# A change to a kernel

A Trainium2 kernel in raw Bass. Each change is traced through the code before it is run; then its result is given, and at the end why.

## The inputs

From the reference program:

~~~python
D_MODEL = 1024
BATCH = 1
SEQ = 512
DEPTH = 1
CHUNK = 64
D_CONV = 1024
CONV_WIDTH = 3
HEAD_DIM = 64
N_HEADS = 16
D_ATT = N_HEADS * HEAD_DIM
Q_BLOCK = 128
N_GROUPS = 4
EXPERTS_PER_GROUP = 8
N_EXPERTS = N_GROUPS * EXPERTS_PER_GROUP
TOP_K = 2
D_EXPERT = 512
MOE_BLOCK = 256
EPS = 1e-6
SPLITS = (D_CONV, D_CONV, D_CONV, D_ATT, D_ATT, D_ATT, N_HEADS, D_MODEL, D_MODEL)
D_IN_PROJ = sum(SPLITS)
DEPTH_2 = 2
RMS_EPS = 1e-6
M_HEADS = 4
M_HEAD_DIM = D_MODEL // 4
M_WIDTH = M_HEADS * M_HEAD_DIM
CONV_K = 4
P_GROUPS = 4
P_WINDOWS = (2, 4, 8, 16)
P_GROUP_DIM = D_MODEL // 4
P_WIDTH = P_GROUPS * P_GROUP_DIM
A_IN = 3 * M_WIDTH + 2 * M_HEADS + 2 * P_WIDTH
A_OUT_IN = M_WIDTH + P_WIDTH
C_HEADS = 8
QK_NOPE = 128
QK_ROPE = 64
QK_HEAD = QK_NOPE + QK_ROPE
V_HEAD = 128
Q_LORA = 384
KV_LORA = 256
C_WIDTH = C_HEADS * V_HEAD
C_IN = Q_LORA + KV_LORA + QK_ROPE + C_WIDTH
ROPE_THETA = 10000.0
N_A = (DEPTH_2 + 1) // 2
N_C = DEPTH_2 // 2
_drawn_inputs = setup_inputs
def setup_inputs(seed=0):
    out = dict(first_inputs(seed))
    for name, value in second_inputs(seed + 1).items():
        if name != "x":
            out[name + "_2"] = value
    return out
def setup_inputs(seed=0):
    import zlib
    import numpy as np
    out = dict(_drawn_inputs(seed))
    spreads = {}
    factors = {'conv_b': 3.604,
     'a_norm_g_2': 2.745,
     'a_conv_b_2': 4.515,
     'a_head_norm_g_2': 7.774,
     'a_skip_2': 8.0,
     'c_norm_g_2': 8.0,
     'c_q_norm_g_2': 8.0,
     'c_kv_norm_g_2': 8.0,
     'c_qn_g_2': 8.0,
     'c_kn_g_2': 8.0}
    for name, (base, spread) in spreads.items():
        noise = np.random.default_rng([zlib.crc32(name.encode()), seed]).standard_normal(out[name].shape)
        drawn = base * np.exp(spread * noise) if base else spread * noise
        out[name] = __import__('jax').numpy.asarray(drawn.astype(out[name].dtype))
    for name, factor in factors.items():
        out[name] = (out[name] * factor).astype(out[name].dtype)
    return out
~~~

## The kernel

This version passes the check below. Parts that the changes do not touch are left out, as marked.

~~~python
from contextlib import ExitStack
import numpy as np
import concourse.bass as bass
from concourse import mybir
F32 = mybir.dt.float32
F32R = mybir.dt.float32r
BF16 = mybir.dt.bfloat16
I32 = mybir.dt.int32
ALU = mybir.AluOpType
ACT = mybir.ActivationFunctionType
AX_X = mybir.AxisListType.X
P = 128
SEQ = 512
D = 1024
TT = SEQ // P
KC = D // P
# ... lines 17 to 25 left out
TOPK = 2
OVF = SEQ * TOPK // CAP - 1
# ... lines 28 to 36 left out
CIN = (QL + KVL + ROPE) // 2
HALF = ROPE // 2
LAST_KEYS = 10
C_SCALE = QKH ** -0.5
LO = 32
BASE = 16512
# ... lines 43 to 48 stand in the diff
C_ID, C_UP, C_ONE, C_CAUSAL, C_CAUSALT, C_BLOCK, C_IOTA, C_INVF, C_RCNT, C_BACK, C_ROW, C_SPARE, C_END = (
    0, 128, 256, 384, 512, 640, 768, 832, 864, 928, 936, 944, 945)
VECS = ["norm_mix_g", "conv_w0", "conv_w1", "conv_w2", "conv_b", "norm_ffn_g", "a_norm_g", "a_conv_w0",
        "a_conv_w1", "a_conv_w2", "a_conv_w3", "a_conv_b", "a_head_norm_g", "a_skip", "a_pool_scale", "c_norm_g"]
V_QN = len(VECS) * KC
V_KVN = V_QN + QL // P
# ... lines 55 to 62 left out
def constants():
# ... lines 64 to 73 left out
    rows = np.arange(TOPK)[:, None] * SEQ + np.arange(TT)[None, :] * P
    c[:, C_ROW:C_SPARE] = rows.reshape(-1)[None, :] + r[:, None] + 1
    c[:, C_SPARE] = TOPK * SEQ + r + 1
# ... lines 77 to 84 left out
def head_steps():
    n, steps, before = H1 * TT, [], ("qk", 0)
    after = {("qk", j): ("qk", j + 1) if j == 6 else ("gatt", j // 2) if j % 2 else ("v1", (j + 1) // 2) for j in range(1, 7)}
    after |= {("v1", s): ("qk", 2 * s + 1) for s in range(4)} | {("gatt", s): ("qk", 2 * s + 2) for s in range(3)}
    after |= {("qk", 6): ("v1", 3), ("v1", 3): ("qk", 7), ("qk", 7): ("gatt", 3), ("gatt", 3): ("att_out", 0)}
    for w in range(KC):
# ... lines 91 to 103 left out
        weight = [1 if key[0] == "v1" else 2 for key, _ in groups]
        place = [(sum(weight[:k + 1]) * len(items) - 1) // sum(weight) for k in range(len(groups))]
        for e, item in enumerate(items):
# ... lines 107 to 109 left out
            for key, _ in here:
# ... lines 111 to 124 left out
def outputs_in_order():
    o = [("hT", 0, j) for j in range(KC)]
# ... lines 127 to 130 left out
    for i, _, done, _, pt, out in head_steps():
# ... lines 132 to 136 left out
    o += [("h2T", 1, TT - 1), ("logits", 0), ("ranks", 0), ("table", 0), ("table", 1)]
    o += [("hT", 1, j) for j in range(KC)] + [("xm", j) for j in range(KC)]
# ... lines 139 to 164 left out
def banks_of(order):
    beside = {key for _, _, done, _, _, _ in head_steps() for key in done}
    used, place, turn, dense = [0] * 8, {}, 0, 0
    for key in order:
# ... lines 169 to 186 left out
        elif key[0] == "logits":
# ... lines 188 to 197 left out
def build_kernel(nc, t):
    with ExitStack() as ctx:
# ... lines 200 to 202 left out
            return at(name, list(shape), dt, A0 + i * BIG + extra)
        sems = {}
        def sem(name):
            if name not in sems:
                sems[name] = ctx.enter_context(nc.semaphore(name))
            return sems[name]
# ... lines 209 to 214 stand in the diff
        place = [MISC]
        def misc(name, shape, dt):
            size = int(np.prod(shape[1:])) * (2 if dt == BF16 else 4)
            x = at(name, shape, dt, place[0])
            place[0] += -(-size // 32) * 32
# ... lines 220 to 238 left out
        tok_w = misc("tok_w", [P, 2, TT], F32)
# ... lines 240 to 250 left out
        def temp(name, i, shape=(P, 512), dt=F32, extra=0):
            return at(name, list(shape), dt, T0 + i * 2048 + extra)
        ident = const[:, C_ID:C_UP]
        def vcol(name, j):
            i = VECS.index(name) * KC + j
            return vec[:, i:i + 1]
        x_tok = big("x_tok", 2, shape=(P, TT, D))
        hT_hi = [big("h1T_hi", 0, F32R), big("h2T_hi", 0, F32R), big("h3T_hi", 4, F32R)]
# ... lines 259 to 269 left out
        x1_tok = big("x1_tok", 6, shape=(P, TT, D))
# ... lines 271 to 290 left out
        junk2 = big("junk2", 5, shape=(P, D))
# ... lines 292 to 296 left out
        xT = temp("xT", 4, (P, KC, CAP))
        sg, hx = temp("sg", 6, (P, FC, CAP)), temp("hx", 6, (P, FC, CAP), extra=1024)
        hxs = temp("hxs", 7, (P, FC, 2 * CAP), F32R)
        y_low = temp("y_low", 8, (CAP, D))
        hxs_last = temp("hxs_last", 0, (P, FC, 2 * CAP), F32R)
        down_hi_last = big("down_hi_last", 3, F32R, (P, FC, D))
# ... lines 303 to 308 stand in the diff
        les2 = temp("les2", 2, (P, TT, EPG), extra=256)
        cand = temp("cand", 2, (P, TT, EPG), extra=512)
        one1 = temp("one1", 2, (P, TT, EPG), extra=768)
        one2 = temp("one2", 2, (P, TT, EPG), extra=1024)
        one_g = temp("one_g", 2, (P, TT, NG), extra=1280)
        cand_g = temp("cand_g", 2, (P, TT, NG), extra=1408)
        eg = temp("eg", 2, (P, TT, NG), extra=1536)
        wide = temp("wide", 3, (P, TT, NG, EPG))
        hot = temp("hot", 4, (P, TOPK, TT, NG, EPG))
        hots = temp("hots", 5, (P, TT, NG, EPG), BF16)
        novf, incl, first, ones_e = (temp(n, 5, (P, NE), extra=512 + 128 * i) for i, n in enumerate(("novf", "incl", "first", "ones_e")))
        hot_block = temp("hot_block", 6, (P, TOPK * TT, NBLK))
        hot_slot = temp("hot_slot", 7, (P, TOPK * TT, CAP))
# ... lines 322 to 325 left out
        starts_e = temp("starts_e", 9, (P, TOPK * TT, NE))
# ... lines 327 to 329 left out
        y1_tok, y2_tok = big("y1_tok", 0, shape=(P, TT, D)), big("y2_tok", 1, shape=(P, TT, D))
        x2g_tok = big("x2g_tok", 7, shape=(P, TT, D))
# ... lines 332 to 392 left out
        y_dram = nc.dram_tensor("y_dram", (TOPK * SEQ + CAP, D), F32).ap()
# ... lines 394 to 421 left out
        for _, here, _, _, _, _ in head_steps():
            for key, _ in here:
# ... lines 424 to 434 left out
        slices1 = len(slices)
# ... lines 436 to 464 left out
        def ring_view(ring, n):
            _, parts, cols = slices[n]
            return ring[n % RINGS][:, 0:parts * cols].rearrange("p (c n) -> p c n", c=parts)
# ... lines 468 to 481 left out
        def bank_of(key):
            return bank[place_of[key][0]]
        def open_bank(pe, key):
# ... lines 485 to 487 left out
            return bank[b]
        def until_made(eng, key):
            eng.wait_ge(results, order[key] + 1)
            return bank_of(key)
        def until_taken(eng, key):
            b, n = place_of[key]
            eng.wait_ge(drained[b], n + 1)
        def took(ins, key):
            return ins.then_inc(drained[place_of[key][0]], 1)
        def gains_of(n):
            key = next(k for k, m in slice_no.items() if m == n)
            return [vcol("c_norm_g", 4 * key[2] + c) for c in range(slices[n][1])]
        plan = head_steps()
        in_pieces = {slice_no[key] for _, _, _, now, _, _ in plan for key, _ in now}
        def splits_before(n):
            return sum(PIECES if m in in_pieces else 1 for m in range(n))
        def landings(n):
            return sum(16 * (len(slices[m][0]) if isinstance(slices[m][0], tuple) else 1) for m in range(n % RINGS, n + 1, RINGS))
# ... lines 506 to 508 left out
        w_landed = [sem(f"w_landed{r}") for r in range(RINGS)]
        w_hi_made, w_lo_made = sem("w_hi_made"), sem("w_lo_made")
        loaded = sem("loaded")
# ... lines 512 to 514 left out
        ssq_made, var_made, root_made, normed = sem("ssq_made"), sem("var_made"), sem("root_made"), sem("normed")
# ... lines 516 to 534 left out
        turned_of = lambda x: turned[:, :].rearrange("p (c n) -> p c n", c=KC)[:, :, half_rows(x)]
# ... lines 536 to 545 left out
        moe_first = order[("hT", 1, 0)]
        def moe_drained(b):
            return len([key for key, (at_, _) in place_of.items() if at_ == b and order[key] < moe_first])
        @block.sync
        def _(sp):
            def load_slice(n):
                src, _, _ = slices[n]
                if n >= RINGS and n not in range(slices1, slices1 + RINGS):
# ... lines 554 to 558 left out
                if isinstance(src, tuple):
                    for b, part in enumerate(src):
                        sp.dma_start(ring_view(raw, n)[:, :, b * P:(b + 1) * P], part).then_inc(w_landed[n % RINGS], 16)
                else:
                    sp.dma_start(ring_view(raw, n), src).then_inc(w_landed[n % RINGS], 16)
# ... lines 564 to 581 left out
            for n in range(slices1):
# ... lines 583 to 586 left out
                if n == slice_no[("mix_out", 0, 0)]:
                    until_taken(sp, ("OT1", KC - 1))
                    sp.dma_start(x1_tok[:, :, :], x_v).then_inc(x_back, 16)
# ... lines 590 to 600 left out
            sp.wait_ge(results, order[("logits", 0)] + 1)
# ... lines 602 to 606 left out
            sp.dma_start(gfin[:, :], t["norm_final_g"].unsqueeze(0).to_broadcast([P, D])).then_inc(gfin_loaded, 16)
# ... lines 608 to 621 left out
            load_slice(slices1)
            load_slice(slices1 + 1)
            sp.wait_ge(down_done, NE - 1)
            load_slice(slices1 + 2)
            count, expert_of = over_values(sp)
            with sp.If(count > 0):
                with sp.Fori(0, OVF) as i:
                    with sp.If(count > i):
                        sp.wait_ge(sem("ovf_free"), i + 1)
                        e = expert_of(i)
                        sp.dma_start(ring_gate[0][:, :, :], gate_src(e)).then_inc(sem("ovf_gate"), 16)
                        sp.dma_start(ring_up[0][:, :, :], up_src(e)).then_inc(sem("ovf_up"), 16)
# ... lines 634 to 642 stand in the diff
            first3 = slice_no[("w_out2", 0, 0)]
            for n in range(slices1 + RINGS, n_slices):
                load_slice(n)
                if n == first3:
                    until_taken(sp, ("zp", KC - 1))
                    sp.wait_ge(x3_stored, 16 * TT)
# ... lines 649 to 658 left out
        def _(pool):
            steps = [0]
            def step(ins):
                steps[0] += 1
                ins.then_inc(pool_step, 1)
                pool.wait_ge(pool_step, steps[0])
# ... lines 665 to 674 left out
            for p in range(2):
                step(nc.gpsimd.memset(ys[p][0:1, :], 0.0))
                pool.dma_start(y_dram[TOPK * SEQ + p:TOPK * SEQ + p + 1, :], ys[p][0:1, :]).then_inc(scattered, 16)
            pool.wait_ge(h2_stored, 16 * TT)
            pool.wait_ge(results, order[("logits", 0)] + 1)
# ... lines 680 to 683 left out
            def scatter(p):
                pool.indirect_dma_start(out=y_dram, out_offset=bass.IndirectOffsetOnAxis(ap=put_row[p][:, :], axis=0),
                                        in_=ys[p][:, :], in_offset=None,
                                        bounds_check=TOPK * SEQ - 1, oob_is_err=False).then_inc(scattered, 16)
# ... lines 688 to 720 left out
            count, _ = over_values(pool)
# ... lines 722 to 727 left out
            with pool.If(count > 0):
                with pool.Fori(0, OVF) as i:
                    with pool.If(count > i):
# ... lines 731 to 743 left out
                        pool.indirect_dma_start(out=y_dram, out_offset=bass.IndirectOffsetOnAxis(ap=put_row[0][:, :], axis=0),
                                                in_=ys[0][:, :], in_offset=None,
                                                bounds_check=TOPK * SEQ - 1, oob_is_err=False).then_inc(sem("ovf_out"), 16)
# ... lines 747 to 776 left out
        def _(act):
            steps, his, ssqs, roots, vars_ = [0], [0], [0], [0], [0]
            def step(ins):
                steps[0] += 1
                ins.then_inc(act_step, 1)
                act.wait_ge(act_step, steps[0])
            def copy(out, in_, scale=1.0):
                return nc.scalar.activation(out, in_, ACT.Copy, scale=scale)
            def split(n, end):
                if n >= end:
                    return
                act.wait_ge(w_landed[n % RINGS], landings(n))
                if first_gained <= n < end_gained:
                    for c, gain in enumerate(gains_of(n)):
                        ins = copy(ring_view(w_hi, n)[:, c, :], ring_view(raw, n)[:, c, :], gain)
                    ins.then_inc(w_hi_made, 1)
                else:
                    copy(ring_view(w_hi, n), ring_view(raw, n)).then_inc(w_hi_made, 1)
# ... lines 795 to 799 left out
            def evict_hi(key, hi, scale=1.0):
                src = until_made(act, key)
                copy(hi, src[:, :], scale).then_inc(hi_made, 1)
            def squares(src, out, col):
                if ssqs[0]:
                    act.wait_ge(ssq_made, ssqs[0])
                ssqs[0] += 1
                nc.scalar.activation(out, src, ACT.Square, accum_out=ssq[:, col:col + 1]).then_inc(ssq_made, 1)
# ... lines 808 to 811 left out
            nc.scalar.dma_start(const[:, :], t["consts"]).then_inc(loaded, 16)
            nc.scalar.dma_start(vec[:, :], t["vecs"]).then_inc(loaded, 16)
            nc.scalar.dma_start(pos_i[:, :], t["positions"]).then_inc(loaded, 16)
            act.wait_ge(sem("mark_set"), 1)
            step(nc.scalar.activation(mark[:, 3:4], mark[:, 5:6], ACT.Sqrt))
            for tt in range(TT):
                act.wait_ge(x_loaded[tt], 16)
                squares(x_tok[:, tt, :], junk0[:, :], tt)
            def right_scaled(r, dst, src, at_=0):
                act.wait_ge(sem(f"factors_made{r}"), 1)
                for tt in range(TT):
# ... lines 823 to 837 stand in the diff
                for a in range(2):
                    j = 2 * jj + a
                    src = until_made(act, ("cc", j))
                    if j >= 2:
                        act.wait_ge(z_made, j - 1)
                    took(copy(cc_t[j % 2][:, :], src[:, :]), ("cc", j))
                for k in range(3):
                    split(n + 2 + k, slices1)
            for s in range(4):
                for j in (2 * s, 2 * s + 1):
                    src = until_made(act, ("gconv", j))
                    took(nc.scalar.activation(mixT[:, j, :], src[:, :], ACT.Sigmoid), ("gconv", j))
                    if j == 2 * s:
                        split(slice_no[("gconv", s)] + 2, slices1)
            until_made(act, ("forget", 0))
            split(slice_no[("forget", 0)] + 2, slices1)
            for s in range(4):
                until_made(act, ("conv_out", 2 * s + 1))
                split(slice_no[("conv_out", s)] + 2, slices1)
# ... lines 857 to 860 left out
            def split_piece(n, q):
                if q == 0:
                    act.wait_ge(w_landed[n % RINGS], landings(n))
                copy(piece_view(w_hi, n, q), piece_view(raw, n, q)).then_inc(w_hi_made, 1)
# ... lines 865 to 881 left out
            split(slice_no[("v1", 0)] + 2, slices1)
            q1_high(0)
            k1_high(0)
            for i, _, done, now, pt, _ in plan:
                for key, q in now:
                    split_piece(slice_no[key], q)
                if i is not None:
# ... lines 889 to 894 left out
                    took(nc.scalar.activation(p_t[i % 4][:, 0:keys], bank_of(("S1", i))[:, 0:keys], ACT.Exp,
# ... lines 896 to 912 left out
            split(slice_no[("att_out", 1)], slices1)
            def attention(n_items, S, PT, O, p_buf, pT_buf, bias_made, scale, among):
                for step_ in range(n_items + LAG):
# ... lines 916 to 923 left out
                    if 0 <= i < n_items:
# ... lines 925 to 931 left out
                        took(nc.scalar.activation(p_buf[i % 4][:, 0:keys], bank_of((S, i))[:, 0:keys], ACT.Exp,
                                                  bias=b_, scale=s_, accum_out=row_sum[:, i % 8:i % 8 + 1]), (S, i))
            for j in range(KC):
                evict_hi(("OT1", j), o1T_hi[:, j, :])
# ... lines 936 to 938 left out
            for s in range(4):
                until_made(act, ("att_out", 2 * s + 1))
                split(slice_no[("att_out", s)] + 2, slices1)
            def mix_squares(n, tt):
                until_taken(act, ("mix_out", n, tt))
                squares(x1_tok[:, tt, 512 * n:512 * n + 512], sq_junk[:, :], tt * 2 + n)
# ... lines 945 to 947 left out
            split_wide("mix_out", 0, KC, slices1)
# ... lines 949 to 987 left out
            def silu(e):
                act.wait_ge(sums_done, each(e, 1, 1))
                nc.scalar.activation(sg[:, :, :], bank[1][:, 0:FC * CAP].rearrange("p (f c) -> p f c", f=FC), ACT.Silu)\
# ... lines 991 to 994 left out
            def gate_copy(e):
                act.wait_ge(gate_done, each(e, 1, 1))
                copy(g_sb[:, :], bank[2][:, :]).then_inc(gate_out, 1)
            def up_copy(e):
                act.wait_ge(up_done, each(e, 1, 1))
                copy(u_sb[:, :], bank[4][:, :]).then_inc(up_out, 1)
            def y_lows(e):
                act.wait_ge(down_done, each(e, 1, 1))
                copy(y_low[:, 0:512], bank[6][CAP:2 * CAP, :])
                copy(y_low[:, 512:1024], bank[7][CAP:2 * CAP, :]).then_inc(y_low_made, 1)
# ... lines 1005 to 1047 left out
            split(slices1, n_slices)
            act.wait_ge(down_done, NE)
            act.wait_ge(y_made, NE - 1)
            copy(y_low[:, 0:512], bank[3][CAP:2 * CAP, :])
            copy(y_low[:, 512:1024], bank[5][CAP:2 * CAP, :]).then_inc(y_low_made, 1)
            count, _ = over_values(act)
            with act.If(count > 0):
                with act.Fori(0, OVF) as i:
                    with act.If(count > i):
                        act.wait_ge(sem("ovf_gate_made"), i + 1)
                        nc.scalar.activation(sg[:, :, :], bank[2][:, 0:FC * CAP].rearrange("p (f c) -> p f c", f=FC),
                                             ACT.Silu).then_inc(sem("ovf_silu"), 1)
                        act.wait_ge(sem("ovf_y_made"), i + 1)
                        copy(ys[0][:, 0:512], bank[6][0:CAP, :])
# ... lines 1062 to 1071 stand in the diff
            for j in range(KC):
                evict_hi(("hT", 1, j), hT_hi[1][:, j, :], vcol("a_norm_g", j))
            split(slices1 + 1, n_slices)
            act.wait_ge(sem("r_fin_made"), 1)
            for tt in range(TT):
                copy(x1_tok[:, tt, :], x2g_tok[:, tt, :], r_fin[:, tt:tt + 1]).then_inc(sem("x3_made"), 1)
# ... lines 1078 to 1083 left out
            for j in range(KC):
                evict_hi(("xm", j), xmT_hi[:, j, :])
# ... lines 1086 to 1136 left out
            for tt in range(TT):
                for h in range(MH):
                    until_taken(act, ("num", h, tt))
                    squares(hm_tok[:, tt, h, :], hsq[:, :], tt * MH + h)
# ... lines 1141 to 1151 left out
            def hm_out(j):
# ... lines 1153 to 1155 left out
                took(copy(hy_t[j % 2][:, :], src[:, :], vcol("a_head_norm_g", j)), ("hmT", j))
# ... lines 1157 to 1190 left out
            def x4_squares(n, tt):
                until_taken(act, ("w_out2", n, tt))
                squares(x4_tok[:, tt, 512 * n:512 * n + 512], sq_junk2[:, :], tt * 2 + n)
            def x4T_high(h, tt):
                src = until_made(act, ("x4T", h, tt))
                copy(hT_hi[2][:, 4 * h:4 * h + 4, tt * P:(tt + 1) * P], src[:, :].rearrange("p (c n) -> p c n", c=4)).then_inc(hi_made, 1)
# ... lines 1197 to 1221 left out
            for tt in range(TT):
                squares(c_tok[:, tt, 0:QL], sq_junk[:, 0:QL], tt)
                squares(c_tok[:, tt, QL:QL + KVL], sq_junk[:, 0:KVL], TT + tt)
                squares(c_tok[:, tt, QL + KVL:], sq_junk[:, 0:ROPE], 2 * TT + tt)
# ... lines 1226 to 1230 left out
            for n in range(2):
# ... lines 1232 to 1236 left out
                if n == 0:
                    for j in range(5):
                        evict_hi(("cT", j), cT_hi[:, j, :], vec[:, V_QN + j:V_QN + j + 1])
            def turned(key, dst, gain=1.0):
                src = until_made(act, key)
                took(copy(dst, src[:, :], gain), key)
            def evict_k(s):
                turned(("knT", s, 0), knT[:, 2 * s, :], vec[:, V_KG:V_KG + 1])
                turned(("knT", s, 1), knT[:, 2 * s + 1, :], vec[:, V_KG:V_KG + 1])
                turned(("kpT", s), kpT[:, s, :])
# ... lines 1247 to 1269 left out
            for s in range(4):
# ... lines 1271 to 1294 left out
                turned(("qnT", s, 0), qnT[:, 2 * s, :], vec[:, V_QG:V_QG + 1])
                turned(("qnT", s, 1), qnT[:, 2 * s + 1, :], vec[:, V_QG:V_QG + 1])
                turned(("qpT", s), qpT[:, s, :])
# ... lines 1298 to 1301 left out
            for j in range(KC):
                evict_hi(("OT3", j), yT3_hi[:, j, :])
# ... lines 1304 to 1306 left out
        def _(pe):
# ... lines 1308 to 1311 left out
            def weights(n):
                pe.wait_ge(w_hi_made, splits_before(n + 1))
                pe.wait_ge(w_lo_made, splits_before(n + 1))
                return ring_view(w_hi, n), ring_view(w_lo, n)
# ... lines 1316 to 1338 left out
            def token_wide(name, n, cols, terms, ready=None, before={}, after=None, tile_ready=None, between={}):
                banks = [bank_of((name, n, tt)) for tt in range(TT)]
# ... lines 1341 to 1365 left out
            def narrow(key, xh, xl):
                w_both, _ = weights(slice_no[key])
# ... lines 1368 to 1370 left out
                    ins = pe.matmul(out[:, :], w_both[:, c, :], xl[:, c, :], start=False, stop=c == KC - 1)
                ins.then_inc(results, 1)
            def transposes(key, pieces):
                out = open_bank(pe, key)
                at_ = 0
                for src, n in pieces:
# ... lines 1377 to 1382 stand in the diff
                        pe.wait_ge(sem(f"left_scaled{r}"), TT)
                    if j == KC // 2:
                        pe.wait_ge(sem(f"right_scaled{r}"), TT)
                    transposes((*key, j), [(src[:, tt, j * P:(j + 1) * P], P) for tt in range(TT)])
            def all_taken(name, n, *rest):
                for j in range(n):
                    until_taken(pe, (name, *rest, j))
            def attention(n_items, S, PT, O, scores, p_buf, pT_buf, v_of, width, ahead):
                for i in range(n_items + LAG + 1):
# ... lines 1392 to 1397 left out
                    if 0 <= k < n_items:
                        out = open_bank(pe, (O, k))
                        until_taken(pe, (PT, k))
                        for b in range(k % TT + 1):
                            ins = pe.matmul(out[:, 0:width], pT_buf[k % 2][:, b, :], v_of(k, b), start=b == 0, stop=b == k % TT)
                        ins.then_inc(results, 1)
# ... lines 1404 to 1409 stand in the diff
                    feature_major(name, jj, lambda j, name=name: (name, j), hT_hi[0], hT_lo[0],
                                  chunk_taken("hT", 0) if name == "cc" else None)
            for s in range(4):
                feature_major("gconv", s, lambda j: ("gconv", j), hT_hi[0], hT_lo[0])
            narrow(("forget", 0), hT_hi[0], hT_lo[0])
            for s in range(4):
                feature_major("conv_out", s, lambda j: ("conv_out", j), yT_hi, yT_lo, chunk_taken("cb"))
            token_major("v1", 0, 256, hT_hi[0], hT_lo[0])
            def dense_group(key, g):
                wh, wl = weights(slice_no[slice_of(key)]) if g == 0 else (ring_view(r, slice_no[slice_of(key)]) for r in (w_hi, w_lo))
                out = open_bank(pe, key) if g == 0 else bank_of(key)
                c = g % KC
                if key[0] == "v1":
                    a = g // KC
                    tk = slice((2 * key[2] + a) * P, (2 * key[2] + a + 1) * P)
                    ins = parts3(out[:, a * 256:(a + 1) * 256], hT_hi[0][:, c, tk], hT_lo[0][:, c, tk], wh[:, c, :], wl[:, c, :],
                                 c == 0, c == KC - 1)
                else:
                    at_ = {"q1": 0, "k1": P, "gatt": key[1] % 2 * P}[key[0]]
                    ins = parts3(out[:, :], wh[:, c, at_:at_ + P], wl[:, c, at_:at_ + P], hT_hi[0][:, c, :], hT_lo[0][:, c, :],
# ... lines 1430 to 1437 left out
            for i, here, _, _, pt, o in plan:
# ... lines 1439 to 1470 left out
            def turn_x1(h, tt):
                until_taken(pe, ("mix_out", h, tt))
                transposes(("h2T", h, tt), [(x1_tok[:, tt, (4 * h + c) * P:(4 * h + c + 1) * P], P) for c in range(4)])
            def logits_of(tt):
                for h in range(2):
                    until_taken(pe, ("h2T", h, tt))
                out = open_bank(pe, ("logits", 0)) if tt == 0 else bank_of(("logits", 0))
# ... lines 1478 to 1503 left out
                ins = pe.matmul(out[:, TT * NE:(TT + 1) * NE], ones_b[:, :], hots[:, b, :, :].rearrange("p g e -> p (g e)"),
                                start=b == 0, stop=b == TT - 1)
            ins.then_inc(results, 1)
            pe.wait_ge(sem("slots_made"), 1)
            out = open_bank(pe, ("table", 0))
# ... lines 1509 to 1514 stand in the diff
                ins = pe.matmul(out[0:CAP, 0:NBLK - NE], hot_slot[:, q, :], hot_block[:, q, NE:], start=q == 0, stop=q == TOPK * TT - 1)
            ins.then_inc(results, 1)
            for b in range(8):
                pe.wait_ge(drained[b], moe_drained(b))
            def turn_pair(c):
                rows = xg[:, :].rearrange("t (p c) -> t c p", c=KC)
                return pe.transpose(turned[:, c * P:(c + 1) * P], rows[:, c, :], ident)
            def turn_rows(done):
                rows = xg[0:CAP, :].rearrange("t (p c) -> t c p", c=KC)
                for c in range(KC):
                    ins = pe.transpose(bank[0][:, c * CAP:(c + 1) * CAP], rows[:, c, :], ident[0:CAP, 0:CAP])
# ... lines 1526 to 1532 left out
            def down_product(w, x, done):
                for a in range(2):
                    for f in range(FC):
                        ins = pe.matmul(bank[6 + a][0:CAP, :], x[:, f, :], w[:, f, a * 512:(a + 1) * 512],
# ... lines 1537 to 1552 left out
            def gate_product(e, p):
                gate_waits(e, p)
                both_halves(bank[2], xs[p], gate_hi, gate_lo[p], ring_gate[p], e, gate_lo_made, gate_done)
# ... lines 1556 to 1559 left out
            def sum_of(k):
                src, f = (g_sb, u_sb)[k // FC], k % FC
                return pe.matmul(bank[1][:, k * CAP:(k + 1) * CAP], src[:, f * P:(f + 1) * P], twice[:, :], start=True, stop=True)
# ... lines 1563 to 1572 left out
            def gate_among(e, p, turn_next):
                gate_waits(e, p)
                for c in range(KC):
                    ins = row_product(bank[2], xs[p], gate_hi, gate_lo[p], ring_gate[p], c, e, gate_lo_made)
# ... lines 1577 to 1592 left out
            def down_both(e, p):
                pe.wait_ge(hx_lo_made, each(e, 1, 1))
                pe.wait_ge(y_made, each(e, 1))
                for f in range(FC):
                    if f % (FC // 2) == 0:
                        pe.wait_ge(down_lo_made, each(e, 2, 1 + f // (FC // 2)))
                    for w in (down_hi, down_lo[p]):
                        for a in range(2):
                            ins = pe.matmul(bank[6 + a][:, :], hxs[:, f, :], w[:, f, a * 512:(a + 1) * 512],
                                            start=f == 0 and w is down_hi, stop=f == FC - 1 and w is not down_hi)
                ins.then_inc(down_done, 1)
            def up_both(e, p):
                both_halves(bank[4], xs[p], up_hi, up_lo[p], ring_up[p], e, up_lo_made, up_done)
# ... lines 1606 to 1625 left out
            for f in range(FC):
                if f % (FC // 2) == 0:
                    pe.wait_ge(down_lo_made, 2 * (NE - 1) + 1 + f // (FC // 2))
                for w in (down_hi_last, down_lo_last):
                    for a in range(2):
                        ins = pe.matmul(bank[(3, 5)[a]][:, :], hxs_last[:, f, :], w[:, f, a * 512:(a + 1) * 512],
                                        start=f == 0 and w is down_hi_last, stop=f == FC - 1 and w is not down_hi_last)
            ins.then_inc(down_done, 1)
            count, _ = over_values(pe)
            with pe.If(count > 0):
                with pe.Fori(0, OVF) as i:
                    with pe.If(count > i):
# ... lines 1638 to 1640 left out
                        pe.wait_ge(sem("ovf_xt"), i + 1)
                        pe.wait_ge(sem("ovf_gate"), i * 16 + 16)
                        up_product(bank[2], ring_gate[0], xT, sem("ovf_gate_made"))
                        pe.wait_ge(sem("ovf_up"), i * 16 + 16)
                        up_product(bank[4], ring_up[0], xT, sem("ovf_up_made"))
                        pe.wait_ge(sem("ovf_hx"), i + 1)
# ... lines 1647 to 1652 stand in the diff
            narrow(("gates", 0), hT_hi[1], hT_lo[1])
            for n in range(2):
                token_wide("om", n, 512, [(hT_hi[1], hT_lo[1], 0), (hT_hi[1], hT_lo[1], 4)])
            all_taken("xm", KC)
            wh, wl = weights(slice_no[("v2", 0)])
            for h in range(MH):
# ... lines 1659 to 1679 left out
            for k, src in enumerate((g_i, g_e)):
                for tt in range(TT):
                    ins = pe.transpose(out[:, (k * TT + tt) * MH:(k * TT + tt + 1) * MH], src[:, tt * P:(tt + 1) * P],
                                       ident[0:MH, 0:MH])
# ... lines 1684 to 1713 left out
            for s in range(4):
# ... lines 1715 to 1718 left out
                feature_major("zm", s, lambda j: ("zm", j), hT_hi[1], hT_lo[1])
            for s in range(4):
                feature_major("xp", s, lambda j: ("xp", j), hT_hi[1], hT_lo[1])
            for s in range(4):
                feature_major("zp", s, lambda j: ("zp", j), hT_hi[1], hT_lo[1])
# ... lines 1724 to 1745 left out
            h3_terms = [(hT_hi[2], hT_lo[2], 0), (hT_hi[2], hT_lo[2], 4)]
# ... lines 1747 to 1810 left out
        def _(dve):
            steps, his, ssqs, norms = [0], [0], [0], [0]
            V = nc.vector
            def step(ins):
                steps[0] += 1
                ins.then_inc(dve_step, 1)
                dve.wait_ge(dve_step, steps[0])
            def split(n, end):
                if n >= end:
                    return
                dve.wait_ge(w_landed[n % RINGS], landings(n))
                dve.wait_ge(w_hi_made, splits_before(n + 1))
                if n in narrow_slices:
                    V.tensor_tensor(ring_view(w_hi, n)[:, :, P // 2:], ring_view(raw, n)[:, :, 0:P // 2],
                                    ring_view(w_hi, n)[:, :, 0:P // 2].bitcast(F32), ALU.subtract).then_inc(w_lo_made, 1)
                elif first_gained <= n < end_gained:
                    for c, gain in enumerate(gains_of(n)):
                        ins = V.scalar_tensor_tensor(out=ring_view(w_lo, n)[:, c, :], in0=ring_view(raw, n)[:, c, :], scalar=gain,
                                                     in1=ring_view(w_hi, n)[:, c, :].bitcast(F32), op0=ALU.mult, op1=ALU.subtract)
                    ins.then_inc(w_lo_made, 1)
                else:
                    V.tensor_tensor(ring_view(w_lo, n), ring_view(raw, n), ring_view(w_hi, n).bitcast(F32), ALU.subtract)\
                        .then_inc(w_lo_made, 1)
            def split_piece(n, q):
                dve.wait_ge(w_hi_made, splits_before(n) + q + 1)
                V.tensor_tensor(piece_view(w_lo, n, q), piece_view(raw, n, q), piece_view(w_hi, n, q).bitcast(F32), ALU.subtract)\
# ... lines 1837 to 1848 left out
            def rsqrt(n, width, waits, src=ssq, halved=False):
                ssqs[0] += waits
                if waits:
                    dve.wait_ge(ssq_made, ssqs[0])
# ... lines 1853 to 1875 left out
                    V.tensor_scalar(dst[:, tt, 0:D // 2], src[:, tt, 0:D // 2], rstd[:, at_ + tt:at_ + tt + 1], None, ALU.mult)\
                        .then_inc(sem(f"left_scaled{r}"), 1)
            def split_sum(val, hi, lo):
                step(V.tensor_copy(hi, val))
                return V.tensor_tensor(lo, val, hi.bitcast(F32), ALU.subtract)
            V.memset(mark[:, 5:6], 1.0).then_inc(sem("mark_set"), 1)
# ... lines 1882 to 1887 stand in the diff
            split(1, slices1)
            for jj in range(4):
                n = slice_no[("cc", jj)]
                split(n + 2, slices1)
                for j in (2 * jj, 2 * jj + 1):
                    z, acc = z_t[j % 2], acc_t[j % 2]
# ... lines 1894 to 1897 left out
                    step(V.tensor_scalar(acc[:, :], z[:, :], vcol("conv_w2", j), vcol("conv_b", j), ALU.mult, ALU.add))
                    step(V.scalar_tensor_tensor(out=acc[:, 1:], in0=z[:, 0:SEQ - 1], scalar=vcol("conv_w1", j), in1=acc[:, 1:],
                                                op0=ALU.mult, op1=ALU.add))
                    took(V.scalar_tensor_tensor(out=acc[:, 2:], in0=z[:, 0:SEQ - 2], scalar=vcol("conv_w0", j), in1=acc[:, 2:],
                                                op0=ALU.mult, op1=ALU.add), ("cu", j))
                    until_taken(dve, ("cu", j))
                split(n + 3, slices1)
# ... lines 1905 to 1909 left out
                split(n + 4, slices1)
            for s in range(4):
                until_made(dve, ("gconv", 2 * s))
                split(slice_no[("gconv", s)] + 2, slices1)
            def log_gate(src, low, x, ab, logs, one, bias, made, log_made):
                step(V.tensor_copy(x[:, :], low))
                step(V.scalar_tensor_tensor(out=x[:, :], in0=src, scalar=bias, in1=x[:, :], op0=ALU.add, op1=ALU.add))
                V.scalar_tensor_tensor(out=ab[:, :], in0=x[:, :], scalar=-1.0, in1=x[:, :], op0=ALU.mult, op1=ALU.max)\
                    .then_inc(made, 1)
# ... lines 1919 to 1926 left out
            split(slice_no[("forget", 0)] + 2, slices1)
            step(V.memset(neg[:, :].bitcast(F32), 0.0))
            step(V.memset(f_one[:, :], 1.0))
            step(V.tensor_tensor(var[:, :], ident[:, 0:H1], ident[:, LO:LO + H1], ALU.add))
            step(V.tensor_tensor(root[:, :], ident[:, 2 * LO:2 * LO + H1], ident[:, 3 * LO:3 * LO + H1], ALU.add))
            step(V.tensor_tensor(pick_r[:, :], var[:, :], root[:, :], ALU.add))
            for s in range(4):
# ... lines 1934 to 1941 left out
                split(slice_no[("conv_out", s)] + 2, slices1)
# ... lines 1943 to 1963 left out
            split(slice_no[("v1", 0)] + 2, slices1)
            q1_low(0)
            k1_low(0)
            for i, _, done, now, pt, o in plan:
# ... lines 1968 to 1992 left out
            split(slice_no[("att_out", 1)], slices1)
# ... lines 1994 to 2017 left out
            for s in range(4):
# ... lines 2019 to 2025 left out
                split(slice_no[("att_out", s)] + 2, slices1)
            dve.wait_ge(x_back, 16)
            def mix_add(n, tt):
                src = until_made(dve, ("mix_out", n, tt))
                xv = x1_tok[:, tt, 512 * n:512 * n + 512]
                took(V.tensor_tensor(xv, src[:, :], xv, ALU.add), ("mix_out", n, tt))
            def gained(n, tt):
                until_taken(dve, ("mix_out", n, tt))
                V.tensor_tensor(h2g[:, tt, 512 * n:512 * n + 512], x1_tok[:, tt, 512 * n:512 * n + 512],
                                g_ffn[:, 512 * n:512 * n + 512], ALU.mult).then_inc(sem("h2_gained"), 1)
            split_wide("mix_out", 0, KC, slices1)
# ... lines 2037 to 2054 left out
            src = until_made(dve, ("logits", 0))
            took(V.tensor_tensor(lg[:, :, :], src[:, 0:TT * 36].rearrange("p (t n) -> p t n", t=TT),
                                 rstd[:, 0:TT].unsqueeze(2).to_broadcast([P, TT, 36]), ALU.mult), ("logits", 0))
            until_taken(dve, ("logits", 0))
# ... lines 2059 to 2063 left out
            on_q = lambda a, n: a.unsqueeze(2).to_broadcast([P, TOPK * TT, n])
            over_q = lambda a, n: a.unsqueeze(1).to_broadcast([P, TOPK * TT, n])
# ... lines 2066 to 2094 left out
            wide2 = hot_slot[:, :, 0:NE].rearrange("p (k t) e -> p k t e", k=TOPK)
            V.tensor_scalar(counts[:, 8:], src[:, TT * NE:(TT + 1) * NE], -1.0, None, ALU.add)
            step(V.tensor_tensor(wide2, of_expert, src[:, 0:TT * NE].rearrange("p (t e) -> p t e", t=TT).unsqueeze(1)
                                 .to_broadcast([P, TOPK, TT, NE]), ALU.mult))
# ... lines 2099 to 2123 left out
            def gated(e):
                dve.wait_ge(silu_made, each(e, 1, 1))
                V.tensor_tensor(hx[:, :, :], sg[:, :, :], bank[1][:, FC * CAP:].rearrange("p (f c) -> p f c", f=FC), ALU.mult)\
# ... lines 2127 to 2130 left out
            def y_sum(e, p):
                dve.wait_ge(y_low_made, each(e, 1, 1))
                dve.wait_ge(scattered, each(e, 16, 16))
                for a in range(2):
                    ins = V.tensor_tensor(ys[p][:, a * 512:(a + 1) * 512], bank[6 + a][0:CAP, :], y_low[:, a * 512:(a + 1) * 512], ALU.add)
# ... lines 2136 to 2155 left out
            V.tensor_tensor(twice[:, :], ident[:, 0:CAP], ident[:, CAP:2 * CAP], ALU.add)
# ... lines 2157 to 2164 left out
            step(V.tensor_tensor(starts_e[:, :, :].rearrange("p (k t) e -> p k t e", k=TOPK), of_expert,
                                 first[:, :].unsqueeze(1).unsqueeze(1).to_broadcast([P, TOPK, TT, NE]), ALU.mult))
# ... lines 2167 to 2185 left out
            step(V.tensor_tensor(tok_w[:, 0, :], den, g_val, ALU.mult))
            step(V.tensor_tensor(tok_w[:, 1, :], tok_w[:, 0, :], e2, ALU.mult))
# ... lines 2188 to 2214 left out
            for a in range(2):
                ins = V.tensor_tensor(ys[1][:, a * 512:(a + 1) * 512], bank[(3, 5)[a]][0:CAP, :], y_low[:, a * 512:(a + 1) * 512], ALU.add)
            ins.then_inc(y_made, 1)
            count, _ = over_values(dve)
            with dve.If(count > 0):
                with dve.Fori(0, OVF) as i:
                    with dve.If(count > i):
                        dve.wait_ge(sem("ovf_turned"), i + 1)
                        V.tensor_copy(xT[:, :, :], bank[0][:, :].rearrange("p (c n) -> p c n", c=KC)).then_inc(sem("ovf_xt"), 1)
                        dve.wait_ge(sem("ovf_silu"), i + 1)
# ... lines 2225 to 2241 stand in the diff
            step(V.tensor_scalar(var[:, 0:TT], ssq[:, 0:TT], 1.0 / D, EPS, ALU.mult, ALU.add))
            step(V.tensor_scalar(ssum[:, 0:TT], ssq[:, TT:2 * TT], 1.0 / D, None, ALU.mult))
            norms[0] += 1
            V.scalar_tensor_tensor(out=var[:, TT:2 * TT], in0=var[:, 0:TT], scalar=EPS, in1=ssum[:, 0:TT],
                                   op0=ALU.mult, op1=ALU.add).then_inc(var_made, 1)
            newton_steps(2 * TT)
            left_scaled(1, x2n_tok, x2g_tok, TT)
            V.tensor_copy(r_fin[:, :], rstd[:, 0:TT]).then_inc(sem("r_fin_made"), 1)
            V.memset(mark[:, 2:3], 0.0).then_inc(sem("r_fin_made"), 1)
            for j in range(KC):
                evict_lo(("hT", 1, j), hT_hi[1][:, j, :], hT_lo[1][:, j, :], vcol("a_norm_g", j))
            split(slices1 + 1, n_slices)
            for s in range(4):
                for j in (2 * s, 2 * s + 1):
# ... lines 2256 to 2262 left out
                    step(V.tensor_scalar(cv[:, :], src[:, :], vcol("a_conv_w3", j), vcol("a_conv_b", j), ALU.mult, ALU.add))
                    for back in (1, 2, 3):
                        ins = V.scalar_tensor_tensor(out=cv[:, back:], in0=src[:, 0:SEQ - back], scalar=vcol(f"a_conv_w{3 - back}", j),
# ... lines 2266 to 2347 left out
            def ya(j):
# ... lines 2349 to 2352 left out
                step(V.scalar_tensor_tensor(out=hy[:, :], in0=hx_t[j % 2][:, :], scalar=vcol("a_skip", j), in1=hy[:, :],
# ... lines 2354 to 2400 left out
            for j in range(KC):
# ... lines 2402 to 2408 left out
                took(V.scalar_tensor_tensor(out=yb[:, :], in0=src[:, :], scalar=vcol("a_pool_scale", j), in1=zpT[:, j, :],
# ... lines 2410 to 2419 left out
            def x4T_low(h, tt):
# ... lines 2421 to 2424 left out
                took(V.tensor_tensor(hT_lo[2][:, 4 * h:4 * h + 4, at_], src[:, :].rearrange("p (c n) -> p c n", c=4),
                                     hT_hi[2][:, 4 * h:4 * h + 4, at_].bitcast(F32), ALU.subtract), ("x4T", h, tt))
# ... lines 2427 to 2565 left out
def kernel(**inputs):
# ... lines 2567 to 2571 left out
    vec_of = {
        "norm_mix_g": a["norm_mix_g"], "conv_b": a["conv_b"], "norm_ffn_g": a["norm_ffn_g"], "a_norm_g": a["a_norm_g_2"][0],
# ... lines 2574 to 2610 left out
~~~

## The check

Each version is built for the chip and then run in the instruction-level simulator with its race detector on. The run must end, and the outputs must be finite and agree with the reference within bounds. A version can fail by a data race, a semaphore race, a deadlock, NaN or inf, wrong values, a read of memory that it has not written, or a refusal by the build. The simulator fills memory that was never written with NaN and refuses most reads of bytes that still belong to an earlier tile.

## Change 1, to the kernel above

~~~diff
--- before.py
+++ after.py
@@ -43,6 +43,7 @@
 SLICE = 8192
 RINGS = 3
 BIG = 16384
+TILES2, TILE_ON_PE = (0, 2, 1, 3), 1
 A0 = BASE + 2 * RINGS * SLICE
 V2_PAD = 128
 MISC = A0 + 8 * BIG + V2_PAD
@@ -209,6 +210,7 @@
         turned = ctx.enter_context(nc.psum_tensor("turned", [P, 1024], F32))
         bank = [turned[:, 512 * (i // 3):512 * (i // 3) + 512] if i in (0, 3)
                 else ctx.enter_context(nc.psum_tensor(f"bank{i}", [P, 512], F32)) for i in range(8)]
+        x2_psum = turned
         raw = [at(f"w_raw{r}", [P, SLICE // 4], F32, BASE + r * SLICE) for r in range(RINGS)]
         w_lo = [at(f"w_lo{r}", [P, SLICE // 4], F32R, BASE + r * SLICE) for r in range(RINGS)]
         w_hi = [at(f"w_hi{r}", [P, SLICE // 4], F32R, BASE + (RINGS + r) * SLICE) for r in range(RINGS)]
@@ -303,6 +305,7 @@
         down_last = big("down_last", 4, shape=(P, FC, D))
         down_lo_last = big("down_lo_last", 4, F32R, (P, FC, D))
         gfin = temp("gfin", 10, (P, D))
+        w_diag = temp("w_diag", 1, (P, TOPK, P))
         w_router = temp("w_router", 0, (P, KC, 36))
         lg = temp("lg", 1, (P, TT, 36))
         les = temp("les", 2, (P, TT, EPG))
@@ -634,9 +637,9 @@
                         sp.dma_start(ring_down[0][:, :, :], down_src(e)).then_inc(sem("ovf_down"), 16)
             sp.wait_ge(moe_done, 1)
             y_v = y_dram[0:TOPK * SEQ, :].rearrange("(k t p) d -> k p t d", k=TOPK, p=P)
-            for tt in range(TT):
-                sp.dma_start(y1_tok[:, tt, :], y_v[0, :, tt, :]).then_inc(sem(f"y_loaded{tt}"), 16)
-                sp.dma_start(y2_tok[:, tt, :], y_v[1, :, tt, :]).then_inc(sem(f"y_loaded{tt}"), 16)
+            for tt in TILES2:
+                sp.dma_start(y1_tok[:, tt, :], y_v[0, :, tt, :]).then_inc(sem(f"y1_loaded{tt}"), 16)
+                sp.dma_start(y2_tok[:, tt, :], y_v[1, :, tt, :]).then_inc(sem(f"y2_loaded{tt}"), 16)
             for tt in range(TT):
                 sp.wait_ge(sem("x3_made"), tt + 1)
                 sp.dma_start(x3_dram[tt * P:(tt + 1) * P, :], x1_tok[:, tt, :]).then_inc(x3_stored, 16)
@@ -823,15 +826,16 @@
                     copy(dst[:, tt, D // 2:], src[:, tt, D // 2:], rstd[:, at_ + tt:at_ + tt + 1]).then_inc(sem(f"right_scaled{r}"), 1)
             take_root(TT)
             right_scaled(0, x_tok, x_tok)
-            split(0, slices1)
+            act.wait_ge(w_landed[0], landings(0))
+            copy(ring_view(w_hi, 0)[:, 0:KC // 2, :], ring_view(raw, 0)[:, 0:KC // 2, :]).then_inc(w_hi_made, 1)
             act.wait_ge(loaded, 48)
+            for j in range(KC):
+                evict_hi(("hT", 0, j), hT_hi[0][:, j, :], vcol("norm_mix_g", j))
             copy(id_b[:, :], ident).then_inc(const_made, 1)
             copy(causal_b[:, :], const[:, C_CAUSAL:C_CAUSALT]).then_inc(const_made, 1)
             copy(block_b[:, :], const[:, C_BLOCK:C_IOTA]).then_inc(const_made, 1)
             copy(up_b[:, :], const[:, C_UP:C_ONE]).then_inc(const_made, 1)
             copy(ones_b[:, :], const[:, C_ONE:C_CAUSAL]).then_inc(const_made, 1)
-            for j in range(KC):
-                evict_hi(("hT", 0, j), hT_hi[0][:, j, :], vcol("norm_mix_g", j))
             split(1, slices1)
             for jj in range(4):
                 n = slice_no[("cc", jj)]
@@ -1062,10 +1066,16 @@
                         copy(ys[0][:, 512:1024], bank[7][0:CAP, :]).then_inc(sem("ovf_ys"), 1)
             step(nc.scalar.activation(mark[:, 3:4], const[:, C_ONE:C_ONE + 1], ACT.Sqrt))
             act.wait_ge(moe_done, 1)
-            for tt in range(TT):
-                act.wait_ge(sem("x2_made"), 2 * tt + 1)
-                squares(x1_tok[:, tt, :], junk2[:, :], tt)
-                act.wait_ge(sem("x2_made"), 2 * tt + 2)
+            made = 0
+            for tt in TILES2:
+                made += 1
+                act.wait_ge(sem("x2_made"), made)
+                if tt == TILE_ON_PE:
+                    squares(x2_psum[:, :], junk2[:, :], tt)
+                else:
+                    squares(x1_tok[:, tt, :], junk2[:, :], tt)
+                    made += 1
+                    act.wait_ge(sem("x2_made"), made)
                 squares(x2g_tok[:, tt, :], junk2[:, :], TT + tt)
             take_root(2 * TT)
             right_scaled(1, x2n_tok, x2g_tok, TT)
@@ -1377,6 +1387,9 @@
                     ins = pe.transpose(out[0:src.shape[-1], at_:at_ + n], src, ident)
                     at_ += n
                 ins.then_inc(results, 1)
+            def idle_turns(out, n):
+                for _ in range(n):
+                    pe.transpose(out[:, 0:P], ident, ident)
             def scaled_turn(r, key, src):
                 for j in range(KC):
                     if j == 0:
@@ -1404,6 +1417,9 @@
                     if i < n_items:
                         scores(i, open_bank(pe, (S, i))).then_inc(results, 1)
             pe.wait_ge(loaded, 48)
+            pe.wait_ge(loaded, 48)
+            pe.wait_ge(ssq_made, 2)
+            idle_turns(bank[7], 27)
             scaled_turn(0, ("hT", 0), x_tok)
             for jj in range(4):
                 for name in ("cc", "cu", "cb"):
@@ -1509,6 +1525,8 @@
             for q in range(TOPK * TT):
                 ins = pe.matmul(out[0:CAP, 0:NE], hot_slot[:, q, :], hot_block[:, q, 0:NE], start=q == 0, stop=q == TOPK * TT - 1)
             ins.then_inc(results, 1)
+            until_taken(pe, ("logits", 0))
+            idle_turns(bank_of(("logits", 0)), 26)
             pe.wait_ge(sem("slots_made"), 2)
             out = open_bank(pe, ("table", 1))
             for q in range(TOPK * TT):
@@ -1647,6 +1665,19 @@
                         pe.wait_ge(sem("ovf_down"), i * 16 + 16)
                         down_product(ring_down[0], hx, sem("ovf_y_made"))
             pe.wait_ge(moe_done, 1)
+            idle_turns(bank[6], 22)
+            for a in range(2):
+                pe.matmul(bank[3 * a][:, :], ident, x1_tok[:, TILE_ON_PE, a * 512:(a + 1) * 512], start=True, stop=False)
+            pe.wait_ge(sem("w_diag_made"), TOPK)
+            pe.wait_ge(sem(f"y1_loaded{TILE_ON_PE}"), 16)
+            for a in range(2):
+                pe.matmul(bank[3 * a][:, :], w_diag[:, 0, :], y1_tok[:, TILE_ON_PE, a * 512:(a + 1) * 512], start=False, stop=False)
+            pe.wait_ge(sem(f"y2_loaded{TILE_ON_PE}"), 16)
+            for a in range(2):
+                ins = pe.matmul(bank[3 * a][:, :], w_diag[:, 1, :], y2_tok[:, TILE_ON_PE, a * 512:(a + 1) * 512], start=False, stop=True)
+            ins.then_inc(sem("x2_summed"), 1)
+            pe.wait_ge(sem("x2_made"), 2 * TT - 2)
+            idle_turns(bank[6], 24)
             scaled_turn(1, ("hT", 1), x2n_tok)
             for s in range(4):
                 feature_major("xm", s, lambda j: ("xm", j), hT_hi[1], hT_lo[1], chunk_taken("hT", 1))
@@ -1882,6 +1913,8 @@
             rsqrt(TT, D, TT)
             left_scaled(0, x_tok, x_tok)
             dve.wait_ge(loaded, 48)
+            dve.wait_ge(w_landed[0], landings(0))
+            step(V.tensor_copy(ring_view(w_hi, 0)[:, KC // 2:, :], ring_view(raw, 0)[:, KC // 2:, :]))
             split(0, slices1)
             for j in range(KC):
                 evict_lo(("hT", 0, j), hT_hi[0][:, j, :], hT_lo[0][:, j, :], vcol("norm_mix_g", j))
@@ -2225,17 +2258,29 @@
                         dve.wait_ge(sem("ovf_up_made"), i + 1)
                         V.tensor_tensor(hx[:, :, :], sg[:, :, :], bank[4][:, 0:FC * CAP].rearrange("p (f c) -> p f c", f=FC), ALU.mult)\
                             .then_inc(sem("ovf_hx"), 1)
+            for q in range(TOPK):
+                V.tensor_scalar(w_diag[:, q, :], ident, tok_w[:, q, TILE_ON_PE:TILE_ON_PE + 1], None, ALU.mult)\
+                    .then_inc(sem("w_diag_made"), 1)
             dve.wait_ge(moe_done, 1)
             split(slices1, n_slices)
-            for tt in range(TT):
-                dve.wait_ge(sem(f"y_loaded{tt}"), 32)
+            made = 0
+            for tt in TILES2:
+                if tt == TILE_ON_PE:
+                    dve.wait_ge(sem("x2_summed"), 1)
+                    made += 1
+                    V.tensor_tensor(x2g_tok[:, tt, :], x2_psum[:, :], gfin[:, :], ALU.mult).then_inc(sem("x2_made"), 1)
+                    continue
+                dve.wait_ge(sem(f"y1_loaded{tt}"), 16)
                 step(V.scalar_tensor_tensor(out=x1_tok[:, tt, :], in0=y1_tok[:, tt, :], scalar=tok_w[:, 0, tt:tt + 1],
                                             in1=x1_tok[:, tt, :], op0=ALU.mult, op1=ALU.add))
+                dve.wait_ge(sem(f"y2_loaded{tt}"), 16)
+                made += 1
                 V.scalar_tensor_tensor(out=x1_tok[:, tt, :], in0=y2_tok[:, tt, :], scalar=tok_w[:, 1, tt:tt + 1],
                                        in1=x1_tok[:, tt, :], op0=ALU.mult, op1=ALU.add).then_inc(sem("x2_made"), 1)
-                if tt == 0:
+                if made == 1:
                     dve.wait_ge(gfin_loaded, 16)
-                dve.wait_ge(sem("x2_made"), 2 * tt + 1)
+                dve.wait_ge(sem("x2_made"), made)
+                made += 1
                 V.tensor_tensor(x2g_tok[:, tt, :], x1_tok[:, tt, :], gfin[:, :], ALU.mult).then_inc(sem("x2_made"), 1)
             ssqs[0] += 2 * TT
             dve.wait_ge(ssq_made, ssqs[0])
~~~

### Trace

1. Hunks in order.
 - Constants: `TILES2 = (0, 2, 1, 3)`, `TILE_ON_PE = 1`.
 - `x2_psum = turned`: a [128, 1024] view of banks 0 and 3.
 - `w_diag`: temp slot 1, 2*128*4 = 1024 B.
 - SP: y loads in `TILES2` order, with `y1_loaded{tt}` and `y2_loaded{tt}` in place of `y_loaded{tt}`.
 - ACT start: half of slice 0's hi copy; the hT evictions move ahead of the five constant copies.
 - ACT, second norm: new order, and tile 1 squared from PSUM.
 - PE: `idle_turns` into bank 7, the logits bank, and bank 6 twice; six matmuls into banks 0 and 3.
 - DVE: the other half of slice 0, `w_diag`, and the new tile loop.

2. Slice 0. ACT copies chunks 0..3 of `ring_view(w_hi, 0)` and increments `w_hi_made` to 1. DVE waits `w_landed[0]` and copies chunks 4..7 under `step`, so that write has completed before `split(0, slices1)`. `w_lo` and `raw` share address BASE, so the subtraction overwrites raw in place. Can it do so while ACT still reads raw? `split` waits `w_hi_made >= splits_before(1)`; slice 0 is not an attention piece, so that is 1, ACT's half. Closed. Can PE read DVE's half too early? `weights` waits on `w_lo_made`, which comes from a DVE instruction issued after the stepped copy. Closed. An F32 to F32R `tensor_copy` on DVE is already how `split_sum` makes hi values, and both operands are in SBUF.

3. The moved ACT copies. `evict_hi(("hT", 0, j))` needs `vec`, and `act.wait_ge(loaded, 48)` stands before it. Does anything needed for hT wait on `const_made`? Just before `scaled_turn(0, ...)`, PE waits on `loaded` and `ssq_made`; DVE up to `evict_lo` waits on `ssq_made`, `var_made`, `root_made`, `loaded`, `w_landed` and `w_hi_made`, besides its own `dve_step`. Neither waits on `const_made`. PE lines 1308 to 1311 are left out. The printed lines hold no cycle, and the later `const_made` total is still five.

4. First idle turns. `idle_turns(bank[7], 27)` writes columns 0..127 with fp32 transposes of `ident`. The constant is loaded at 48, the sum of all three DMAs. `ssq_made >= 2` comes from ACT alone, whose `squares` wait on one another, so the count is unambiguous; those squares need only x loads and `mark_set`. Nothing has been read from bank 7 yet, and its later users are written by PE too; the Trainium skill's tensor-engine page says matmuls start and complete in program order. Closed.

5. Idle turns in the logits bank. `until_taken(pe, ("logits", 0))` waits for DVE's `took` on the scaled copy into `lg`, and `src` is rebound afterwards. Could ranks or table 0 sit in the same bank and be read by DVE at that time? That lies in `banks_of`, whose deciding lines are left out, with a branch of its own for logits. No printed line shows an overlap; this stays a small residue.

6. `w_diag`. Who else holds slot 1? `lg` does, during routing. `hxs_last` fills slot 0 exactly: 4*128*4 = 2048 B, so it ends where slot 1 begins. Other slot 1 names may be in the omitted lines. DVE writes `w_diag` after its last `y_made` increment. That instruction waited on `y_low_made`, which follows `down_done >= NE`, so PE's expert products are finished. With overflow, DVE has also passed `ovf_up_made` for the last trip, after the row turns and up products. `tok_w` is a misc buffer written under `step`. PE waits `w_diag_made >= 2`, and both increments are DVE's. Closed on the printed lines.

7. PE sum for tile 1. After `moe_done`: identity times `x1_tok` with start into banks 0 and 3, then two diagonal products without start. The groups are in different 2 KiB banks, so neither start clears the other's bits, as the Trainium skill's PSUM page requires. Each output is 512 fp32, exactly one bank. The value is x1 + w0*y1 + w1*y2, since a diagonal stationary operand equals its transpose. Each y DMA has its own semaphore, waited on at 16. Is `x1_tok` tile 1 stable? DVE skips it through `continue`; ACT overwrites it only after `r_fin_made`, which follows all squares and therefore `x2_summed`. Closed.

8. Are old readers of banks 0, 3 and 6 done? ACT and DVE read bank 3 for the last expert before `y_made`. The overflow path reads bank 0 into `xT`, and ACT copies bank 6 before `ovf_ys`, ahead of the overflow scatter. PE waits `moe_done` before every new write here. The omitted Pool tail sets that semaphore, and the SP load of `y_dram` already depends on it meaning that all scatters have landed. Closed on that basis.

9. `x2_made` by hand. DVE tile 0: made 1 (x2), 2 (x2g). Tile 2: 3, 4. Tile 1: 5. Tile 3: 6, 7. ACT waits 1, 2, 3, 4, 5, 6, 7, with tile 1 using 5 for both its squares. All increments are from one strict FIFO engine. PE's wait `2 * TT - 2` = 6 means tile 3's x2 is made. That needs `x2_summed`, which PE gave earlier, so there is no cycle. `made == 1` holds just after tile 0's x2, so gfin is waited for before its first use.

10. PSUM readers. Do DVE and ACT collide on banks 0 and 3? DVE's multiply reads `x2_psum` and increments to 5; ACT squares only after 5. DVE then works in SBUF. The multiply has one PSUM input and one SBUF input, which is legal, and ACT may read PSUM. PE meanwhile idles in bank 6. The next PE writes to banks 0 and 3 are `scaled_turn(1, ...)`, behind `left_scaled1`. DVE reaches `left_scaled` after waiting on all of `ssq_made`; ACT's own root and scaling come after its squares. Closed.

11. Counts and the tail. ACT still makes 2*4 = 8 squares, matching `ssqs[0] += 2 * TT`; the columns are tt and TT + tt, so order does not matter. `x2g_tok` tile 1 is written by DVE before ACT's square of it and before `left_scaled`. SP's y loads do not depend on PE's tile. Semaphores grow by six (four more y ones, `w_diag_made`, `x2_summed`); the total is not printed.

12. Weighing. No fault follows from the printed lines. The residues are the bank of the logits against ranks and tables, unseen names in slot 1, and the semaphore total. The riskiest new access is the shared read of `x2_psum` by DVE and ACT, closed by ACT's wait on `x2_made` at 5. The forecast is a pass.

Verdict before the run: it passes the check (chance of passing: 86 in 100).

### Result

The version passed the check. It also gave the right result on a Trainium2 chip.

## Why change 1 passed

A near version failed with a data race:

~~~text
PsumBankConflict: PSUM bank conflict (core 0): Activation READ(turned) and the earlier DVE READ(turned) both use PSUM bank 0, partitions 0-31, and nothing orders them: the earlier instruction is DVE instruction #942 and engine Activation is only synchronized with DVE instructions through #941.
Prior Instruction I-12519 : DVE TensorTensor wait:S[x2_summed]>=1 out=[dt.float32@x2g_tok_209_set+1024:[[4096, 128], [1, 1024]]] in=[dt.float32@turned_set:[[1024, 128], [1, 1024]], dt.float32@gfin_175_set:[[1024, 128], [1, 1024]]] op=AluOpType.mult  update:S[x2_made]++1
[cut]
~~~

From that version to this one:

~~~diff
--- before.py
+++ after.py
@@ -1069,13 +1069,12 @@
             made = 0
             for tt in TILES2:
+                made += 1
+                act.wait_ge(sem("x2_made"), made)
                 if tt == TILE_ON_PE:
-                    act.wait_ge(sem("x2_summed"), 1)
                     squares(x2_psum[:, :], junk2[:, :], tt)
                 else:
+                    squares(x1_tok[:, tt, :], junk2[:, :], tt)
                     made += 1
                     act.wait_ge(sem("x2_made"), made)
-                    squares(x1_tok[:, tt, :], junk2[:, :], tt)
-                made += 1
-                act.wait_ge(sem("x2_made"), made)
                 squares(x2g_tok[:, tt, :], junk2[:, :], TT + tt)
             take_root(2 * TT)
~~~

The place most open to failure is the product of tile 1 in `x2_psum`, which spans banks 0 and 3 and has two readers on different engines. DVE reads it in `V.tensor_tensor(x2g_tok[:, tt, :], x2_psum[:, :], gfin[:, :], ALU.mult)`, and ACT reads it in `squares(x2_psum[:, :], junk2[:, :], tt)`. The PSUM page of the Trainium skill says two engines may not access one bank and quadrant at once, reads against reads included.

This version keeps them apart with `act.wait_ge(sem("x2_made"), made)` ahead of the branch. Tiles 0 and 2 bring `made` to 4, so for tile 1 ACT waits for 5, and the fifth increment is the one DVE's multiply gives on completion. ACT therefore starts after that read has ended.

In the near version ACT waited there only for `x2_summed`, the same semaphore DVE's multiply waits for. PE's increment released both readers together. The message names the pair: the Activation read of `turned` against DVE instruction #942, with `wait:S[x2_summed]>=1`, Activation being synchronized with DVE only through #941. The wait on `x2_made` came after ACT's read there, too late to order it.

The trace in hindsight. The forecast was right. Step 10 decided it: it asked whether DVE and ACT collide on banks 0 and 3 and closed that with the wait for 5. Step 9's counts hold on recount: increments 1, 2, 3, 4, 5, 6, 7, PE waiting for 6.



Steps 3, 5, 6, 8 and 11 rested partly on left-out lines: PE's opening, `banks_of`, other slot 1 names, the Pool tail that gives `moe_done`, and the semaphore total. The pass settles these doubts for the simulated run and the build. An overflow trip of the experts is not shown to have run.

To carry over. When a change lets two engines read one PSUM result, check that one reader waits on the other's completion increment; a wait by both on the producer's semaphore leaves the two reads unordered.
